# A change to a kernel

A Trainium2 kernel in raw Bass. Each change is traced through the code before it is run; then its result is given, and at the end why.

## The inputs

From the reference program:

~~~python
D_MODEL = 1024
BATCH = 1
SEQ = 512
DEPTH = 1
N_FOURIER_GROUPS = 4
FOURIER_GROUP_DIM = 128
FOURIER_WIDTH = N_FOURIER_GROUPS * FOURIER_GROUP_DIM
DIL_PATTERNS = ((128, 1), (512, 4), (2048, 16))
N_DIL_GROUPS = 3
HEADS_PER_DIL_GROUP = 4
DIL_HEAD_DIM = 64
DIL_HEADS = N_DIL_GROUPS * HEADS_PER_DIL_GROUP
DIL_WIDTH = DIL_HEADS * DIL_HEAD_DIM
DIL_OUT_WIDTH = HEADS_PER_DIL_GROUP * DIL_HEAD_DIM
MEM_LEN = 256
MEM_HEADS = 4
MEM_HEAD_DIM = 128
MEM_WIDTH = MEM_HEADS * MEM_HEAD_DIM
N_BRANCHES = 3
COL_A_END = FOURIER_WIDTH
COL_B_END = COL_A_END + 3 * DIL_WIDTH
COL_C_END = COL_B_END + MEM_WIDTH
COL_TOTAL = COL_C_END + N_BRANCHES * D_MODEL
REL_BUCKETS = 32
REL_MAX_DIST = 1024
PEER_HEADS = 8
PEER_KEYS = 128
PEER_EXPERTS = PEER_KEYS * PEER_KEYS
PEER_QUERY_DIM = 128
PEER_HALF = PEER_QUERY_DIM // 2
PEER_TOPK = 16
PEER_CHUNK = 128
ALPHA = (2.0 * DEPTH) ** 0.25
BETA = (8.0 * DEPTH) ** -0.25
LN_EPS = 1e-5
NEG_INF = -1e30
_drawn_inputs = setup_inputs
def setup_inputs(seed: int = 0) -> dict:
    key = jax.random.key(seed)
    ks = jax.random.split(key, 24)
    f32 = jnp.float32
    def nrm(k, shape, scale):
        return jax.random.normal(k, shape, f32) * scale
    return {
        "x": nrm(ks[0], (BATCH, SEQ, D_MODEL), 1.0),
        "mem": nrm(ks[1], (BATCH, MEM_LEN, D_MODEL), 1.0),
        "rel_bias": nrm(ks[2], (REL_BUCKETS, DIL_HEADS), 0.5),
        "ln0_g": 1.0 + nrm(ks[3], (D_MODEL,), 0.02),
        "ln0_b": nrm(ks[4], (D_MODEL,), 0.02),
        "w_in": nrm(ks[5], (DEPTH, D_MODEL, COL_TOTAL), D_MODEL ** -0.5),
        "b_in": nrm(ks[6], (DEPTH, COL_TOTAL), 0.02),
        "w_a": nrm(ks[7], (DEPTH, FOURIER_WIDTH, D_MODEL), FOURIER_WIDTH ** -0.5),
        "w_b": nrm(ks[8], (DEPTH, DIL_OUT_WIDTH, D_MODEL), DIL_OUT_WIDTH ** -0.5),
        "w_c": nrm(ks[9], (DEPTH, MEM_WIDTH, D_MODEL), MEM_WIDTH ** -0.5),
        "w_mem_kv": nrm(ks[10], (DEPTH, D_MODEL, 2 * MEM_WIDTH), D_MODEL ** -0.5),
        "w_o": nrm(ks[11], (DEPTH, D_MODEL, D_MODEL), BETA * D_MODEL ** -0.5),
        "ln1_g": 1.0 + nrm(ks[12], (DEPTH, D_MODEL), 0.02),
        "ln1_b": nrm(ks[13], (DEPTH, D_MODEL), 0.02),
        "w_pq": nrm(ks[14], (DEPTH, D_MODEL, PEER_HEADS * PEER_QUERY_DIM), D_MODEL ** -0.5),
        "sub_keys1": nrm(ks[15], (DEPTH, PEER_KEYS, PEER_HALF), PEER_HALF ** -0.5),
        "sub_keys2": nrm(ks[16], (DEPTH, PEER_KEYS, PEER_HALF), PEER_HALF ** -0.5),
        "u_tab": nrm(ks[17], (DEPTH, PEER_EXPERTS, D_MODEL), D_MODEL ** -0.5),
        "v_tab": nrm(ks[18], (DEPTH, PEER_EXPERTS, D_MODEL), BETA),
        "ln2_g": 1.0 + nrm(ks[19], (DEPTH, D_MODEL), 0.02),
        "ln2_b": nrm(ks[20], (DEPTH, D_MODEL), 0.02),
    }
def setup_inputs(seed=0):
    import zlib
    import numpy as np
    out = dict(_drawn_inputs(seed))
    spreads = {}
    factors = {'b_in': 3.191, 'ln2_g': 2.836, 'ln2_b': 2.949}
    for name, (base, spread) in spreads.items():
        noise = np.random.default_rng([zlib.crc32(name.encode()), seed]).standard_normal(out[name].shape)
        drawn = base * np.exp(spread * noise) if base else spread * noise
        out[name] = __import__('jax').numpy.asarray(drawn.astype(out[name].dtype))
    for name, factor in factors.items():
        out[name] = (out[name] * factor).astype(out[name].dtype)
    return out
~~~

## The kernel

This version passes the check below. Parts that the changes do not touch are left out, as marked.

~~~python
from contextlib import ExitStack
import math
import numpy as np
import concourse.bass as bass
from concourse import mybir
F32 = mybir.dt.float32
F32R = mybir.dt.float32r
F16 = mybir.dt.float16
U32 = mybir.dt.uint32
U16 = mybir.dt.uint16
I32 = mybir.dt.int32
ALU = mybir.AluOpType
ACT = mybir.ActivationFunctionType
AX = mybir.AxisListType
P = 128
D = 1024
SEQ = 512
TILES = SEQ // P
EVEN, ODD = SEQ // 2 + 1, SEQ // 2 - 1
GT = 2
GW = GT * P
DK = D // P
MEM = 256
CHUNK = 256
RING = 4
LATE_RING = 3
BANKS = 8
BUCKETS = 32
DIL_HEADS = 4
HD = 64
DELTAS = 2 * P
TABLES = 2 * TILES - 1 + 2
BETA_CUTS = [0, 512, 1024, 1536, 1792, 2048, 2304]
BETA_GROUP = [0, 0, 0, 0, 1, 2]
SCALE_B = HD ** -0.5
SCALE_C = 128 ** -0.5
ALPHA = 2.0 ** 0.25
EPS = 1e-5
RSQRT_GUESS = float(0x5F3759DF)
HEADS = 8
TOPK = 16
KEYS = 128
LOWEST = -3.0e38
GROUPS = ((0,), (1, 2, 3))
WIDTHS = tuple(len(tiles) * P for tiles in GROUPS)
GATHER = (0, 1)
DENSE = (2, 3)
DN = len(DENSE) * HEADS
GN = len(GATHER) * HEADS
STEPS = DN + GN
ROWS = 5
TAB_RING = 3
KEY_ROWS = KEYS
CHUNKS = 2
CW = KEYS // CHUNKS
BT = 8
BI = 4
BATCHES = GW // BT
LAG = TOPK + 9
PAIRS_IN = GN * TOPK + LAG
TOP_AT = 6
GATE_UP = 2.0 ** 15
ACT_LAG = 2
YO_PAIRS, TAIL_PAIRS = 54, 64
TOP_PAIRS = 42
NORM_PAIRS = 6
REST_PAIRS = 13
SHARE_AFTER = 5
STEP_PAIR = 2
TOP_ROWS, TOP_COLS = 4, 4
CANDS = TOP_ROWS * TOPK + (TOPK - TOP_ROWS) * TOP_COLS
KEY_BITS, ROW_BITS = 7, 11
X_PAIRS = (9, 0)
V_PAIRS = (92, PAIRS_IN - TAIL_PAIRS - NORM_PAIRS - TOP_PAIRS - REST_PAIRS - sum(X_PAIRS) - 92)
SUM_FROM = TAIL_PAIRS + NORM_PAIRS + TOP_PAIRS + REST_PAIRS - LAG
SUMMED = range(SUM_FROM, SUM_FROM + X_PAIRS[0])
KEPT = 2 * BT
GRP = 8
GATED_LAG = 4
AHEAD = 4
LAST = 3
WIDE_FROM = 66
FAST = range(71, KEYS - LAST, 2)
HIGH_AHEAD, LOW_AHEAD = 3, 2
LATE_LAG = 6
OUT_CHUNKS = D // CHUNK
AHEAD_AT = {BATCHES // 8 + k * BATCHES // AHEAD: k for k in range(AHEAD)}
FIRST_STEPS = 4
TOP_PAIR = {40: 4, 80: 6, 108: 8, 134: 10, 166: 12, 198: 14}
YO_UNITS = 24
DOTS_UNTIL = 7
HELD, EXP_AT = 48, 51
TOP_FROM, TOP_END = 0, 56
BACK_AT = KEYS - 8
ZA, QK, VV, QC, GA = range(0, 2), range(2, 8), range(8, 11), range(11, 13), range(13, 25)
SPLIT = list(ZA) + list(QK) + list(QC)
HALF_K = DK // 2
SPLIT_X = 2 * TILES + 2
PAIRS = TILES * DIL_HEADS
BRANCH_ORDER = [(2 * jj + i, b) for jj in range(DK // 2) for b in range(3) for i in range(2)]
BRANCH_AT = {key: n for n, key in enumerate(BRANCH_ORDER)}
SIGS = 4
EARLY_GATES = 2
EARLY_NEXT = 1
EXTRA = 2
def tail_pairs(n):
    if n < YO_UNITS:
        if n < DOTS_UNTIL:
            return LAG * (n + 1) // DOTS_UNTIL
        return min(YO_PAIRS, LAG + (YO_PAIRS - LAG) * (n + 1 - DOTS_UNTIL) // (YO_UNITS - 2 - DOTS_UNTIL))
    return min(TAIL_PAIRS, YO_PAIRS + (n + 1 - YO_UNITS))
def chunk_pairs(c):
    return TAIL_PAIRS + NORM_PAIRS + TOP_PAIRS + REST_PAIRS + (X_PAIRS[0] + V_PAIRS[0] if c else 0)
def x_pairs(c, b):
    return chunk_pairs(c) + X_PAIRS[c] * b // BATCHES
def v_pairs(c, i):
    return x_pairs(c, BATCHES) + V_PAIRS[c] * i // CW
def by_vector(n):
    return n - max(0, min(n, SUMMED.stop) - SUMMED.start)
class Units:
    def __init__(self):
        self.index, self.bank, self.reader, self.ordinal, self.before = {}, {}, {}, {}, {}
        self.emptied = {"act": 0, "dve": 0}
        self.owner = [None] * BANKS
        self.turn = 0
    def add(self, key, reader, bank=None, width=1):
        if bank is None and width == 2:
            self.turn = (self.turn + self.turn % 2) % BANKS
            bank, self.turn = self.turn, (self.turn + 2) % BANKS
        if bank is None:
            bank, self.turn = self.turn, (self.turn + 1) % BANKS
        self.before[key] = {self.owner[b] for b in range(bank, bank + width)} - {None}
        for b in range(bank, bank + width):
            self.owner[b] = key
        self.index[key], self.bank[key], self.reader[key] = len(self.index), bank, reader
        self.emptied[reader] += 1
        self.ordinal[key] = self.emptied[reader]
def gate_units(g):
    gates = []
    for n in range(0, len(BRANCH_ORDER), 2):
        two = BRANCH_ORDER[n:n + 2]
        gates += [(("G", g, j, b), "act") for j, b in two] + [(("Yo", g, j, b), "dve") for j, b in two]
    return gates
def out_units(g):
    return [(("WO", g, c, r), "dve") for c in range(4) for r in range(len(GROUPS[g]))]
def score_units(g, n):
    return [(("SC", g, n), "act")]
def score_tiles(g):
    return DENSE + GROUPS[1][0:1] if g else GROUPS[0]
def query_units(g):
    out = [(("h1T", tile, q), "act") for tile in GROUPS[g] for q in range(2)]
    for n in range(HEADS):
        out.append((("Q", g, n), "act"))
        if n >= 1:
            out += score_units(g, n - 1)
    return out + score_units(g, HEADS - 1)
def tail_units():
    first, second = gate_units(0), gate_units(1)
    return (first + out_units(0) + second[:EARLY_NEXT] + query_units(0) + second[EARLY_NEXT:] + out_units(1)
            + query_units(1))
def dense_units():
# ... lines 162 to 170 left out
    for e in range(KEYS):
        out.append((("V", e), None))
        if CW + AHEAD + e < KEYS:
            out.append((("S", CW + AHEAD + e), "act"))
    return out
def plan():
# ... lines 177 to 223 left out
    for key, reader in dense_units():
        if key[0] == "S":
            u.add(key, reader, bank=key[1] % 2 + (6 if CW <= key[1] < CW + AHEAD else 0))
        elif key[0] == "X":
            u.add(key, reader, bank=2 + 2 * (key[1] % 2), width=2)
        elif key[0] == "ET":
            u.add(key, reader, bank=6 + key[1])
    return u
def chunk_of(key):
    what, g = key[0:2]
    if what == "h1T":
        return None
    if what == "G":
        return "in", GA[0] + 4 * key[3] + key[2] // 2, g
    if what == "Yo":
        return "abc"[key[3]], key[2] // 2, g
    if what == "WO":
        return "o", key[2], g
    return ("pq", key[2] // 2, g) if what == "Q" else None
def chunk_plan():
    c = []
    for n in range(4):
        c.append((("kv", n), ("kT", 2 * n + 1) if n < 2 else ("vm", n - 2, 1)))
    for n in list(ZA) + list(QK):
        c.append((("in", n), ("z", 2 * n + 1)))
    for n in QC:
# ... lines 250 to 253 left out
    for key, _ in tail_units():
        if chunk_of(key) is not None:
            final[chunk_of(key)] = key
    c += list(final.items())
    late = next(i for i, (key, _) in enumerate(c) if key == ("in", GA[0], 1))
    out, loads = [], {}
    held = {RING + j: ("S0", PAIRS - 1) for j in range(EXTRA)}
    for i, (key, last) in enumerate(c):
        if i < late:
            slot = i % RING
        elif i < late + EXTRA:
            slot = RING + i - late
        else:
            slot = (i - late - 1) % LATE_RING
        loads[slot] = loads.get(slot, 0) + 1
        out.append((key, last, slot, held.get(slot), 16 * loads[slot]))
        held[slot] = last
    return out, late
def build(nc, x, mem, rel_bias, ln0_g, ln0_b, w_in, b_in, w_a, w_b, w_c, w_mem_kv, w_o,
          ln1_g, ln1_b, w_pq, sub_keys1, sub_keys2, u_tab, v_tab, ln2_g, ln2_b,
          c_onehot, c_mask, c_chan, c_cos, c_sin, u_cols, out):
    beta_dram = nc.dram_tensor("beta_rows", [DIL_HEADS * TABLES, DELTAS], F32).ap()
    beta_copies = nc.dram_tensor("beta_copies", [DIL_HEADS * TABLES, P, DELTAS], F32).ap()
    gates_kept = nc.dram_tensor("gates_kept", [CW // GRP, P, GW // KEPT, GRP * KEPT], F32).ap()
    h_kept = nc.dram_tensor("h_kept", [P, GT * D], F32).ap()
    tile_rows = lambda t: t[0].rearrange("(m r) d -> r m d", r=TILES)
    x_rows, out_rows = tile_rows(x), tile_rows(out)
    units, (chunks, late) = plan(), chunk_plan()
    chunk_at = {c[0]: c for c in chunks}
    ctx = ExitStack()
    with ctx:
        def sb(name, shape, dt=F32):
            return ctx.enter_context(nc.sbuf_tensor(name, shape, dt))
        def sem(name):
            return ctx.enter_context(nc.semaphore(name))
        K = 256
        def parts_at(name, kb, size, k):
            with nc.sbuf_tensor(f"below_{name}", [P, kb * K], F32), nc.sbuf_tensor(name, [P, size * K], F32R) as t:
                return t[:].rearrange("p (k n) -> p k n", k=k)
        hT_high = [parts_at(f"hT_high{kb}", kb, 8, 4) for kb in (32, 178)]
        hT_low = parts_at("hT_low", 90, 16, DK)
        w_high = [[parts_at(f"w_high{kb}", kb, 4, 4) for kb in halves]
                  for halves in ((66, 70), (130, 134), (84, 152), (60, 156))]
        v_high = parts_at("v_high", 178, 8, 2)
        v_low = parts_at("v_low", 144, 24, 2 * TAB_RING)
        a_high = parts_at("a_high", 100, 4, 4)
        a_low = parts_at("a_low", 170, 4, 4)
        w_low = [parts_at(f"w_low{slot}", kb, 8, DK) for slot, kb in enumerate((40, 48, 162, 170))]
        arena = sb("arena", [P, 186 * K])
        def at(kb, size):
            return arena[:, kb * K:(kb + size) * K]
        h = at(0, 16).rearrange("p (r d) -> p r d", r=TILES)
        hT = at(16, 16).rearrange("p (k s) -> p k s", k=DK)
        gains = at(32, 8).rearrange("p (a d) -> p a d", a=2)
        slot01 = at(40, 16).rearrange("p (s k n) -> p s k n", s=2, k=DK)
        o_0 = at(56, 5).rearrange("p (k s) -> p k s", k=10)
        merged = at(66, 12).rearrange("p (k s) -> p k s", k=DK)
        sig = at(78, 6).rearrange("p (b s) -> p b s", b=SIGS)
        part = at(84, 3).rearrange("p (b s) -> p b s", b=2)
        qT = at(61, 3).rearrange("p (b s) -> p b s", b=2)
        scores = [at(170, 16).rearrange("p (s k) -> p s k", s=GN), at(88, 16).rearrange("p (s k) -> p s k", s=DN)]
        u_ring = at(104, 4 * ROWS).rearrange("p (j d) -> p j d", j=ROWS)
        v_ring = at(124, 4 * ROWS).rearrange("p (j d) -> p j d", j=ROWS)
        ut_ring = at(144, 4 * TAB_RING).rearrange("p (j k e) -> p j k e", j=TAB_RING, k=DK)
        vt_ring = at(156, 4 * TAB_RING).rearrange("p (j d) -> p j d", j=TAB_RING)
        acts = at(40, 64).rearrange("p (e t) -> p e t", e=CW)
        y_acc = hT[:, :, 0:P]
        ahead = hT[:, :, P:2 * P].rearrange("p (e r) t -> p e r t", e=AHEAD)
        onehots = arena[:, 8 * K:16 * K].bitcast(F16)
        hots = onehots.rearrange("p (b g x e t) -> p b g x e t", b=2, g=BT // BI, x=2, t=BI)
        hotg_1 = sb("hotg_1", [P, 2 * KEYS * BT], F16)
        hotg = [t.rearrange("p (g i e t) -> p g i e t", g=BT // BI, i=2, t=BI)
                for t in (vt_ring[:, TAB_RING - 1, :].bitcast(F16), hotg_1[:])]
        kept = at(170, 8).rearrange("p (j e t) -> p j e t", j=2, t=KEPT)
        gates_back = [t.rearrange("p (q e t) -> p q e t", e=GRP, t=KEPT) for t in (at(8, 8), at(170, 8))]
        slot23 = at(162, 16).rearrange("p (s k n) -> p s k n", s=2, k=DK)
        slot45 = at(124, 16).rearrange("p (s k n) -> p s k n", s=2, k=DK)
        o_1 = at(146, 15).rearrange("p (k s) -> p k s", k=10)
# ... lines 332 to 352 left out
        KK = sb("KK", [P, 2 * P])
# ... lines 354 to 386 left out
        ps = ctx.enter_context(nc.psum_tensor("ps", [P, BANKS, 512], F32))
# ... lines 388 to 403 left out
        u_used, v_used = sem("u_used"), sem("v_used")
        ut_landed = [sem(f"ut_landed{j}") for j in range(TAB_RING)]
        vt_landed = [sem(f"vt_landed{j}") for j in range(2 * TAB_RING)]
        vt_used = sem("vt_used")
        expert_ready, best_ready, gate_ready = sem("expert_ready"), sem("best_ready"), sem("gate_ready")
        logits_ready, exps_ready = sem("logits_ready"), sem("exps_ready")
# ... lines 410 to 413 left out
        gates_landed, regated = [sem(f"gates_landed{j}") for j in range(2)], sem("regated")
        h_out, h_in, h_scaled = sem("h_out"), sem("h_in"), sem("h_scaled")
        out_ready, out_stored = sem("out_ready"), sem("out_stored")
        v_high_ready, v_low_ready = sem("v_high_ready"), sem("v_low_ready")
        y_full = sem("y_full")
        def bank(key, lo=0, hi=512):
            return ps[:, units.bank[key], lo:hi]
        def two_banks(key, lo, hi):
            b = units.bank[key]
            return ps[:, b:b + 2, :].rearrange("p a b -> p (a b)")[:, lo:hi]
        def wait_full(eng, key):
            eng.wait_ge(full, units.index[key] + 1)
        def wait_done(eng, key):
            eng.wait_ge(emptied[units.reader[key]], units.ordinal[key])
        def tokens(g):
            return slice(GROUPS[g][0] * P, GROUPS[g][0] * P + WIDTHS[g])
        def attended_of(r):
            return o[0] if r == 0 else o[1][:, :, (r - 1) * P:r * P]
        def query(g, n):
            return qT[:, (g * HEADS + n) % 2, 0:WIDTHS[g]]
        def score_of(s):
            g, i = divmod(s, DN)
            return scores[g][:, i, :]
        def v_turn(e):
            if e < WIDE_FROM:
                return e % TAB_RING, e // TAB_RING, e - TAB_RING
            turn, j = divmod(e - WIDE_FROM, 2 * TAB_RING)
            if j >= TAB_RING:
                return j, turn, e - 2 * TAB_RING if turn else None
            return j, WIDE_FROM // TAB_RING + turn, e - 2 * TAB_RING if turn else e - TAB_RING
        def v_place(e):
            j = v_turn(e)[0]
            return vt_ring[:, j, :] if j < TAB_RING else ut_ring[:, j - TAB_RING].rearrange("p k e -> p (k e)")
        def v_parts(e):
            j = v_turn(e)[0]
            return v_high[:, FAST.index(e) % 2, :], v_low[:, j + TAB_RING if j < TAB_RING else j - TAB_RING, :]
        def a_parts(e):
            return a_high[:, FAST.index(e) % 4, :], a_low[:, FAST.index(e) % 4, :]
        def act_slot(e):
            return e if e < CW else e - CW - AHEAD
        def landed_at(n):
            return 16 * (n // ROWS + 1)
        def ring_place(slot):
            return (slot01, slot23, slot45)[slot // 2][:, slot % 2]
        def split_chunk(n):
            slot = chunk_at["in", n][2]
            high = w_high[1 + n if n in ZA else (n - QK[0]) % 2 if n in QK else n - QC[0] + 2]
            return high, slot01[:, slot] if slot < 2 else slot23[:, slot - 2], w_low[slot]
        def quads(ap):
            return ap.rearrange("p (a b) -> p a b", a=4)
        block = ctx.enter_context(nc.Block())
        @block.sync
        def _(sp):
            row = lambda a: a.rearrange("(a n) -> a n", a=1).broadcast_to([P, D])
            sp.dma_start(mem_sb, mem[0].rearrange("(m p) d -> p m d", p=P)).then_inc(mem_in, 16)
            def load(i):
                key, _, slot, before, _ = chunks[i]
                what, n = key[0:2]
                if before is not None:
                    wait_full(sp, before)
                dst = ring_place(slot)
                w = {"kv": w_mem_kv, "in": w_in, "a": w_a, "b": w_b, "c": w_c, "o": w_o, "pq": w_pq}[what]
                sp.dma_start(dst[:, 0:w.shape[2], :], w[n]).then_inc(ring_in[slot], 16)
            load(0)
            load(1)
            for r in range(TILES):
                sp.dma_start(h[:, r, :], x_rows[r]).then_inc(x_in, 16)
            for i in range(2, 8):
                load(i)
# ... lines 483 to 498 left out
            for i in range(EXTRA):
                load(late + i)
            for i in list(range(late - 4, late)) + list(range(late + EXTRA, len(chunks))):
                load(i)
            wait_full(sp, ("Yo", 1, DK - 1, 2))
            def u_table(e):
                if e >= TAB_RING:
                    wait_full(sp, ("S", e - TAB_RING))
                sp.dma_start(ut_ring[:, e % TAB_RING], u_cols[e]).then_inc(ut_landed[e % TAB_RING], 16)
            def v_table(e):
                j, _, before = v_turn(e)
                if before is None:
                    wait_full(sp, ("S", KEYS - 1))
                elif before >= 0:
                    sp.wait_ge(vt_used, before + 1)
                sp.dma_start(v_place(e), v_tab[0, e * KEYS:(e + 1) * KEYS, :]).then_inc(vt_landed[j], 16)
            for e in range(TAB_RING):
                u_table(e)
            sp.wait_ge(h1_ready, TILES)
# ... lines 518 to 520 left out
            wait_full(sp, ("Q", 1, HEADS - 1))
            for e in range(TAB_RING - 1):
                v_table(e)
            for e in range(TAB_RING, CW + TAB_RING):
                u_table(e)
            for q in range(GW // KEPT):
# ... lines 527 to 529 left out
                for b in range(q * KEPT // BT, (q + 1) * KEPT // BT):
                    if b in AHEAD_AT:
                        u_table(CW + AHEAD_AT[b] + TAB_RING)
            wait_full(sp, ("X", BATCHES - 1))
            v_table(TAB_RING - 1)
            def gates_in(j):
                if j >= 2:
                    sp.wait_ge(regated, j - 1)
                sp.dma_start(gates_back[j % 2].rearrange("p q e t -> p q (e t)"), gates_kept[j]).then_inc(gates_landed[j % 2], 16)
            for j in range(2):
                sp.wait_ge(gates_out[j], 16 * (GW // KEPT // 2))
            for e in range(TAB_RING, KEYS):
                if e == BACK_AT:
                    sp.wait_ge(u_used, GN * TOPK)
                    sp.wait_ge(h_out, 16)
                    sp.dma_start(h_back, h_kept.rearrange("p (r d) -> p r d", r=GT)).then_inc(h_in, 16)
                v_table(e)
                if CW + AHEAD + e < KEYS:
                    u_table(CW + AHEAD + e)
                if e < 2 + TAB_RING:
                    gates_in(e - TAB_RING)
                elif e % GRP == GRP - 1 and 2 * GRP < e < CW + 2:
                    gates_in(e // GRP)
            for n, t in enumerate(GATHER):
# ... lines 554 to 589 left out
            def u_row(s, k):
                n = s * TOPK + k
                if n >= ROWS:
                    pool.wait_ge(u_used, n - ROWS + 1)
                nc.gpsimd.indirect_dma_start(
                    out=u_ring[:, n % ROWS, :], out_offset=None, in_=u_tab[0],
                    in_offset=bass.IndirectOffsetOnAxis(ap=experts[:, s, k:k + 1], axis=0)
                    ).then_inc(u_landed[n % ROWS], 16)
            def v_row(s, k):
                n = s * TOPK + k
                if n >= ROWS:
                    if n - ROWS in SUMMED:
                        pool.wait_ge(v_summed, n - ROWS - SUMMED.start + 1)
                    else:
                        pool.wait_ge(v_used, by_vector(n - ROWS) + 1)
                nc.gpsimd.indirect_dma_start(
                    out=v_ring[:, n % ROWS, :], out_offset=None, in_=v_tab[0],
                    in_offset=bass.IndirectOffsetOnAxis(ap=experts[:, s, k:k + 1], axis=0)
                    ).then_inc(v_landed[n % ROWS], 16)
# ... lines 609 to 619 left out
        def _(pe):
            def begin(key):
                for k in sorted(units.before[key], key=lambda k: units.index[k]):
                    wait_done(pe, k)
            def chunk(key):
                _, _, slot, _, value = chunk_at[key]
                pe.wait_ge(ring_in[slot], value)
                return ring_place(slot)
            def mm(dst, lhsT, rhs, start, stop):
                return nc.tensor.matmul(dst, lhsT, rhs, start=start, stop=stop, skip_group_check=True)
            def product(key, dst, pairs):
                begin(key)
                for n, (lhsT, rhs) in enumerate(pairs):
                    last = mm(dst, lhsT, rhs, n == 0, n == len(pairs) - 1)
                last.then_inc(full, 1)
            def transposes(key, srcs):
                begin(key)
                for n, src in enumerate(srcs):
                    last = nc.tensor.transpose(bank(key, n * P, (n + 1) * P), src, ident[:])
                last.then_inc(full, 1)
# ... lines 640 to 669 left out
            def split_terms(n, k):
                high, _, low = split_chunk(n // 2)
                cols = slice((n % 2) * P, (n % 2 + 1) * P)
                w_h, w_l, x_h, x_l = high[k // HALF_K][:, k % HALF_K, cols], low[:, k, cols], \
                    hT_high[k // HALF_K][:, k % HALF_K, :], hT_low[:, k, :]
                return (w_h, x_l), (w_h, x_h), (w_l, x_h)
            def project_by_halves(n):
                key = ("z", n)
                begin(key)
                for half in (1, 0):
                    pe.wait_ge(split_ready, SPLIT_X + 2 if n // 2 else SPLIT_X // (1 + half))
                    for k in range(HALF_K * half, HALF_K * (half + 1)):
                        for i, (w, x) in enumerate(split_terms(n, k)):
                            last = mm(bank(key), w, x, half == 1 and k == HALF_K and i == 0,
                                      half == 0 and k == HALF_K - 1 and i == 2)
                last.then_inc(full, 1)
# ... lines 686 to 707 left out
            def project_split(n):
                pe.wait_ge(split_ready, SPLIT_X + 2 * SPLIT.index(n // 2))
                product(("z", n), bank(("z", n)), [term for k in range(DK) for term in split_terms(n, k)])
            for n in list(range(4, 16)) + list(range(22, 26)):
                project_split(n)
            wait_done(pe, ("z", 25))
            def raw_scores(i):
                r, hd = divmod(i, DIL_HEADS)
                key = ("S0", i)
                begin(key)
                rows = slice(HD * (hd % 2), HD * (hd % 2) + HD)
                toks = slice(r * P, (r + 1) * P)
                mm(two_banks(key, 768, 1024), zT[:, 12 + hd, toks], kT[:, hd, :], True, True)
                mm(two_banks(key, 0, 512), zT[rows, hd // 2, toks], zT[rows, 6 + hd // 2, :], True, True)
                for g in (1, 2):
                    last = mm(two_banks(key, 384 + 128 * g, 512 + 128 * g), zT[rows, 2 * g + hd // 2, toks],
                              zT[rows, 6 + 2 * g + hd // 2, toks], True, True)
                last.then_inc(full, 1)
# ... lines 726 to 812 left out
            def table_dots(e):
                key = ("S", e)
                pe.wait_ge(ut_landed[e % TAB_RING], 16 * (e // TAB_RING + 1))
                product(key, bank(key, 0, GW), [(ut_ring[:, e % TAB_RING, k, :], hT[:, k, GW:2 * GW]) for k in range(DK)])
            def scatter(b):
                key = ("X", b)
                pe.wait_ge(hot_ready, b + 1)
                begin(key)
                if b >= 2:
                    pe.wait_ge(spilled, b - 1)
                for t in range(BT):
                    into = ps[:, units.bank[key] + t // BI, t % BI:BI * KEYS:BI]
                    for i in range(2):
                        last = mm(into, hots[:, b % 2, t // BI, 1, :, t % BI], hotg[b % 2][:, t // BI, i, :, t % BI],
                                  i == 0, i == 1)
                last.then_inc(full, 1)
            def weigh(n):
                j = n - SUMMED.start
                if j == 0:
                    for e in range(CW - 2, CW):
                        wait_done(pe, ("S", e))
                pe.wait_ge(v_landed[n % ROWS], landed_at(n))
                pe.wait_ge(diag_ready, j + 1)
                for half in range(2):
                    last = mm(ps[:, half, :], diag[:, j % 2, :], v_ring[:, n % ROWS, half * 512:(half + 1) * 512],
                              j == 0, j == len(SUMMED) - 1)
                last.then_inc(v_summed, 1)
            def gated(e):
                if CW <= e < CW + AHEAD:
                    return ahead[:, e - CW]
                return acts[:, act_slot(e), :].rearrange("p (r t) -> p r t", r=GT)
            def table_sums(e):
# ... lines 845 to 849 left out
                if e in FAST:
                    pe.wait_ge(v_low_ready, 2 * (FAST.index(e) + 1))
                    (v_h, v_l), (a_h, a_l) = v_parts(e), a_parts(e)
                    for r in range(GT):
                        toks = slice(r * P, (r + 1) * P)
                        for half in range(2):
                            cols = slice(half * 512, (half + 1) * 512)
                            for a, v in ((a_h, v_l), (a_h, v_h), (a_l, v_h)):
                                last = mm(y_ps[:, r, cols], a[:, toks], v[:, cols], False, False)
                    last.then_inc(vt_used, 1)
                    return
                pe.wait_ge(vt_landed[v_turn(e)[0]], 16 * (v_turn(e)[1] + 1))
                for r in range(GT):
                    for half in range(2):
                        last = table_sum(e, r, half)
                last.then_inc(vt_used, 1)
            def table_sum(e, r, half):
                return mm(y_ps[:, r, half * 512:(half + 1) * 512], gated(e)[:, r],
                          v_place(e)[:, half * 512:(half + 1) * 512], e == 0, e == KEYS - 1)
            def last_sums():
                for e in range(KEYS - LAST, KEYS):
                    pe.wait_ge(vt_landed[v_turn(e)[0]], 16 * (v_turn(e)[1] + 1))
                for r in range(GT):
                    for half in range(2):
                        for e in range(KEYS - LAST, KEYS):
                            last = table_sum(e, r, half)
                        last.then_inc(y_full, 1)
# ... lines 877 to 897 left out
        def _(sca):
            done = emptied["act"]
            def take(key, dst, src, func=ACT.Copy, **kw):
                wait_full(sca, key)
                nc.scalar.activation(dst, src, func, **kw).then_inc(done, 1)
            for m in range(2):
# ... lines 904 to 907 left out
            def high_weights(n):
                _, _, slot, _, value = chunk_at["in", n]
                sca.wait_ge(ring_in[slot], value)
                high, whole, _ = split_chunk(n)
                for half in (1, 0):
                    nc.scalar.activation(high[half], whole[:, HALF_K * half:HALF_K * (half + 1), :], ACT.Copy
                                         ).then_inc(high_ready, 1)
            def high_inputs(r, half):
                wait_done(sca, ("h0T", r, half))
                nc.scalar.activation(hT_high[half][:, :, r * P:(r + 1) * P],
                                     hT[:, HALF_K * half:HALF_K * (half + 1), r * P:(r + 1) * P], ACT.Copy
                                     ).then_inc(high_ready, 1)
# ... lines 920 to 924 left out
            take(("bT",), bT[:], bank(("bT",), 0, 50))
            wait_done(sca, ("bT",))
            for r in range(TILES):
                for q in range(2):
                    take(("h0T", r, q), hT[:, 4 * q:4 * q + 4, r * P:(r + 1) * P], quads(bank(("h0T", r, q))))
                high_inputs(r, 1)
            sca.wait_ge(h0_ready, TILES)
            for r in range(TILES):
                high_inputs(r, 0)
            high_weights(ZA[1])
            for n in range(4):
                take(("z", n), zaT[:, n, :], bank(("z", n)), ACT.Identity, bias=bT[:, n:n + 1])
            for n in list(range(4, 16)) + list(range(22, 26)):
                place = n - 4 if n < 16 else n - 10
                take(("z", n), zT[:, place, :], bank(("z", n)), ACT.Identity, bias=bT[:, n:n + 1])
            def exps(i):
                sca.wait_ge(nm_ready, i + 1)
                if i >= 2:
                    wait_full(sca, ("T1", i - 2))
                key = ("S0", i)
                nc.scalar.activation(prob[:, i % 2, 0:768], prob[:, i % 2, 0:768], ACT.Exp, scale=SCALE_B,
                                     bias=nm[:, i % 2, 0:1], accum_out=sums[:, i % 2, 0:1]).then_inc(exp_ready, 1)
                nc.scalar.activation(prob[:, i % 2, 768:1024], two_banks(key, 768, 1024), ACT.Exp, scale=SCALE_C,
                                     bias=nm[:, i % 2, 1:2], accum_out=sums[:, i % 2, 1:2]).then_inc(done, 1)
            exps(0)
            for i in range(PAIRS):
                if i + 1 < PAIRS:
                    exps(i + 1)
                if i >= 2:
                    wait_full(sca, ("O", i - 2))
                take(("T0", i), probT[:, i % 2, 0:4, :], quads(bank(("T0", i))))
            def tail_unit(key):
                what, g = key[0:2]
                if what == "G":
                    j, b = key[2:]
                    at_n = BRANCH_AT[j, b]
                    if at_n >= SIGS or g >= 1:
                        wait_done(sca, ("Yo", g - (at_n < SIGS)) + BRANCH_ORDER[at_n - SIGS])
                    n = 2 * GA[0] + 8 * b + j
                    take(key, sig[:, at_n % SIGS, 0:WIDTHS[g]], bank(key, 0, WIDTHS[g]), ACT.Sigmoid, bias=bT[:, n:n + 1])
                elif what == "h1T":
                    tile, q = key[1:]
                    take(key, hT[:, 4 * q:4 * q + 4, tile * P:(tile + 1) * P], quads(bank(key)))
                elif what == "Q":
                    n = key[2]
                    if n >= 2:
                        wait_full(sca, score_units(g, n - 2)[-1][0])
                    elif g >= 1:
                        wait_full(sca, score_units(g - 1, HEADS - 2 + n)[-1][0])
                    take(key, query(g, n), bank(key, 0, WIDTHS[g]))
                elif what == "SC":
                    n = key[2]
                    halves = two_banks(key, 0, 1024).rearrange("p (x k) -> p x k", x=2)
                    if g == 1:
                        wait_full(sca, key)
                        for r in range(GT):
                            nc.scalar.activation(scores[1][:, r * HEADS + n, :].rearrange("p (x k) -> p x k", x=2),
# ... lines 982 to 985 left out
            def gates_of(s):
                sca.wait_ge(best_ready, s // STEP_PAIR + 1)
                nc.scalar.activation(gate[:, s, :], best[:, s, :], ACT.Exp, bias=neg_max[:, s:s + 1],
                                     accum_out=gate_sum[:, s:s + 1]).then_inc(gate_ready, 1)
            def activate(s):
                sca.wait_ge(u_used, (s + 1) * TOPK)
                nc.scalar.activation(act[:, s % 2, :], dots[:, s % 2, :], ACT.Gelu).then_inc(act_ready, 1)
            def after_pairs(lo, hi):
                for p in range(lo, hi):
                    s, k = divmod(p, TOPK)
                    if k == TOPK - 1 and s < GN:
                        activate(s)
                    if p in TOP_PAIR:
                        for s in range(TOP_PAIR[p], TOP_PAIR[p] + STEP_PAIR):
                            gates_of(s)
            def table_acts(e):
                if CW <= e < CW + AHEAD:
                    take(("S", e), ahead[:, e - CW],
                         bank(("S", e), 0, GW).rearrange("p (r t) -> p r t", r=GT), ACT.Gelu)
                    return
                if e >= CW:
                    sca.wait_ge(vt_used, act_slot(e) + 1)
                take(("S", e), acts[:, act_slot(e), :], bank(("S", e), 0, GW), ACT.Gelu)
            def diagonal(n):
                j, (s, k) = n - SUMMED.start, divmod(n, TOPK)
                sca.wait_ge(coef_ready, s + 1)
                if j >= 2:
                    sca.wait_ge(v_summed, j - 1)
                nc.scalar.activation(diag[:, j % 2, :], ident[:], ACT.Copy, scale=coef[:, s % 2, k:k + 1]
                                     ).then_inc(diag_ready, 1)
            def spill(b):
                key, (q, i) = ("X", b), divmod(b, KEPT // BT)
                wait_done(sca, key)
                if q >= 2:
                    sca.wait_ge(gates_out[q % 2], 16 * (q // 2))
                bk = units.bank[key]
                nc.scalar.activation(kept[:, q % 2, :, i * BT:(i + 1) * BT].rearrange("p e (k t) -> p k e t", k=2),
                                     ps[:, bk:bk + 2, 4 * CW:8 * CW].rearrange("p k (e t) -> p k e t", t=4),
                                     ACT.Copy).then_inc(spilled, 1)
            def high_parts(e):
                f, (j, turn, _) = FAST.index(e), v_turn(e)
                sca.wait_ge(vt_landed[j], 16 * (turn + 1))
                if f >= 2:
                    sca.wait_ge(vt_used, FAST[f - 2] + 1)
                nc.scalar.activation(v_parts(e)[0], v_place(e), ACT.Copy).then_inc(v_high_ready, 1)
                sca.wait_ge(regated, (e - CW) // GRP + 1)
                nc.scalar.activation(a_parts(e)[0], acts[:, act_slot(e), :], ACT.Copy).then_inc(v_high_ready, 1)
            tail, n = tail_units(), 0
            for key, reader in tail:
                if reader == "act":
                    tail_unit(key)
                elif key[1] == 1:
                    if n == 1:
                        for s in range(FIRST_STEPS):
                            gates_of(s)
                    if n >= 3:
                        after_pairs(tail_pairs(n - 3), tail_pairs(n - 2))
                    n += 1
            after_pairs(tail_pairs(n - 3), TAIL_PAIRS + NORM_PAIRS)
            top_pairs = lambda e: TAIL_PAIRS + NORM_PAIRS + min(TOP_PAIRS, max(0, e - TOP_FROM) * TOP_PAIRS // (TOP_END - TOP_FROM))
            rest_pairs = lambda e: top_pairs(CW) + REST_PAIRS * max(0, e - TOP_END) // (CW - TOP_END)
            for e in range(CW):
                if e == EXP_AT:
                    sca.wait_ge(logits_ready, 1)
                    nc.scalar.activation(gate[:, GN:STEPS, :], gate[:, GN:STEPS, :], ACT.Exp).then_inc(exps_ready, 1)
                table_acts(e)
                after_pairs(top_pairs(e), top_pairs(e + 1))
                after_pairs(rest_pairs(e), rest_pairs(e + 1))
            after_pairs(rest_pairs(CW), chunk_pairs(0))
            for b in range(BATCHES):
                spill(b)
                if b in AHEAD_AT:
                    table_acts(CW + AHEAD_AT[b])
                after_pairs(x_pairs(0, b), x_pairs(0, b + 1))
                for p in range(x_pairs(0, b), x_pairs(0, b + 1)):
                    diagonal(p - LAG)
            for c in range(CHUNKS):
                for i in range(CW):
                    if c + 1 < CHUNKS and CW + AHEAD + i < KEYS:
                        table_acts(CW + AHEAD + i)
                    lag = LATE_LAG if c else ACT_LAG
                    if c * CW + i + HIGH_AHEAD in FAST and c:
                        high_parts(c * CW + i + HIGH_AHEAD)
                    after_pairs(v_pairs(c, max(0, i - lag)), v_pairs(c, max(0, i + 1 - lag)))
                after_pairs(v_pairs(c, CW - lag), v_pairs(c, CW))
            sca.wait_ge(h_in, 16)
            nc.scalar.activation(h_back, h_back, ACT.Copy, scale=ALPHA).then_inc(h_scaled, 1)
        @block.vector
        def _(dve):
            done = emptied["dve"]
            class Chain:
                def __init__(self, base):
                    self.base, self.n = base, 0
                def value(self):
                    return self.base + self.n
                def add(self, *ins):
                    for x in ins:
                        x.then_inc(dve_step, 1)
                        self.n += 1
                def wait(self):
                    dve.wait_ge(dve_step, self.value())
                def link(self, *ins):
                    self.add(*ins)
                    self.wait()
            c = Chain(0)
            def column_stats(x, i, j, parts):
                width = D // parts
                c.add(nc.vector.bn_stats(stats[:, i, j, :], x[:, j * width:(j + 1) * width]))
# ... lines 1094 to 1110 left out
            def normalised(x, r, cols, ready):
                c.link(nc.vector.scalar_tensor_tensor(
                    out=x[:, cols], in0=x[:, cols], scalar=moments[:, r, 0:1], in1=gains[:, 0, cols],
                    op0=ALU.subtract, op1=ALU.mult))
                nc.vector.scalar_tensor_tensor(
                    out=x[:, cols], in0=x[:, cols], scalar=rs[:, 4, r:r + 1], in1=gains[:, 1, cols],
                    op0=ALU.mult, op1=ALU.add).then_inc(ready, 1)
            def layer_norm(x, tiles, landed, value, ready):
                for i, r in enumerate(tiles):
                    for j in range(2):
                        column_stats(x(r), i, j, 2)
                c.wait()
                inverse_deviations(tiles, 2)
                dve.wait_ge(landed, value)
                for r in tiles:
                    normalised(x(r), r, slice(0, D), ready)
            h_tile = lambda r: h[:, r, :]
            dve.wait_ge(x_in, 16 * TILES)
            layer_norm(h_tile, list(range(TILES)), gain_in, 32, h0_ready)
            wait_full(dve, ("KK",))
            dve.wait_ge(consts, 7)
            nc.vector.tensor_copy(KK[0:HD, 0:P], bank(("KK",), 0, P)[0:HD])
            nc.vector.tensor_copy(KK[HD:P, P:2 * P], bank(("KK",), 0, P)[HD:P]).then_inc(done, 1)
            def split(x, high, low):
                c.link(nc.vector.tensor_copy(high, x))
                nc.vector.tensor_tensor(low, x, high.bitcast(F32), ALU.subtract).then_inc(split_ready, 1)
            def split_weights(n):
                _, _, slot, _, value = chunk_at["in", n]
                dve.wait_ge(ring_in[slot], value)
                if QK[2] <= n <= QK[-1]:
                    wait_full(dve, ("z", 2 * (n - 2) + 1))
                high, whole, low = split_chunk(n)
                for i in range(2):
                    rows = slice(4 * i, 4 * i + 4)
                    split(whole[:, rows, :], high[i], low[:, rows, :])
            def low_weights(n, half, highs):
                high, whole, low = split_chunk(n)
                rows = slice(HALF_K * half, HALF_K * (half + 1))
                dve.wait_ge(high_ready, highs)
                nc.vector.tensor_tensor(low[:, rows, :], whole[:, rows, :], high[half].bitcast(F32), ALU.subtract
                                        ).then_inc(split_ready, 1)
            def low_inputs(r, half, highs):
                rows, toks = slice(HALF_K * half, HALF_K * (half + 1)), slice(r * P, (r + 1) * P)
                dve.wait_ge(high_ready, highs)
                nc.vector.tensor_tensor(hT_low[:, rows, toks], hT[:, rows, toks],
                                        hT_high[half][:, :, toks].bitcast(F32), ALU.subtract
                                        ).then_inc(split_ready, 1)
# ... lines 1158 to 1215 left out
            def normalise(i):
                wait_done(dve, ("S0", i))
                dve.wait_ge(exp_ready, i + 1)
                c.link(nc.vector.reciprocal(rinv[:, i % 2, :], sums[:, i % 2, :]))
                nc.vector.tensor_scalar(prob[:, i % 2, 0:768], prob[:, i % 2, 0:768], rinv[:, i % 2, 0:1], None,
                                        ALU.mult)
                nc.vector.tensor_scalar(prob[:, i % 2, 768:1024], prob[:, i % 2, 768:1024], rinv[:, i % 2, 1:2],
                                        None, ALU.mult).then_inc(prob_ready, 1)
            def take_attended(i):
                r, hd = divmod(i, DIL_HEADS)
                key = ("O", i)
                wait_full(dve, key)
                rows = slice(HD * (hd % 2), HD * (hd % 2) + HD)
                nc.vector.tensor_copy(attended_of(r)[rows, 4 + hd // 2, :], bank(key, 0, P)[rows])
                nc.vector.tensor_copy(attended_of(r)[:, 6 + hd, :], bank(key, P, 2 * P)).then_inc(done, 1)
# ... lines 1231 to 1287 left out
            def first_norm(g):
                c.wait()
                inverse_deviations(list(GROUPS[g]), OUT_CHUNKS)
                dve.wait_ge(gain_in, 64)
                for r in GROUPS[g]:
                    normalised(h_tile(r), r, slice(0, D), h1_ready)
# ... lines 1294 to 1369 left out
            def logits():
                mine = slice(GN, STEPS)
                c.wait()
                raw = keys_raw.rearrange("p n x k -> p (n x k)")
                c.link(nc.vector.tensor_scalar(raw, raw, KEYS - 1, None, ALU.bitwise_and))
                c.add(nc.vector.tensor_copy(keys_of.rearrange("p x n k -> p n x k"), keys_raw))
                nc.vector.tensor_tensor(gate[:, mine, :], best[:, mine, :],
                                        best[:, mine, 0:1].broadcast_to([P, DN, TOPK]), ALU.subtract
                                        ).then_inc(logits_ready, 1)
            def shares():
                mine = slice(GN, STEPS)
                dve.wait_ge(exps_ready, 1)
                c.link(nc.vector.tensor_reduce(gate_sum[:, mine], gate[:, mine, :], AX.X, ALU.add))
                c.link(nc.vector.reciprocal(gate_inv[:, mine], gate_sum[:, mine]))
                nc.vector.tensor_tensor(gate[:, mine, :], gate[:, mine, :],
                                        gate_inv[:, mine].unsqueeze(2).broadcast_to([P, DN, TOPK]), ALU.mult
                                        ).then_inc(shares_ready, 1)
# ... lines 1387 to 1403 left out
            def dot(s, k):
                n = s * TOPK + k
                if k == 0 and s >= 2:
                    dve.wait_ge(act_ready, s - 1)
                dve.wait_ge(u_landed[n % ROWS], landed_at(n))
                row = u_ring[:, n % ROWS, :]
                nc.vector.tensor_tensor_reduce(row, row, h[:, GATHER[s // HEADS], :], 1.0, 0.0, ALU.mult, ALU.add,
                                               dots[:, s % 2, k:k + 1]).then_inc(u_used, 1)
            def coefficient(s):
                dve.wait_ge(gate_ready, s + 1)
                c.link(nc.vector.reciprocal(gate_inv[:, s:s + 1], gate_sum[:, s:s + 1]))
                dve.wait_ge(act_ready, s + 1)
                read = [n for n in SUMMED if n // TOPK <= s - 2]
                if read:
                    dve.wait_ge(diag_ready, len(read))
                nc.vector.scalar_tensor_tensor(
                    out=coef[:, s % 2, :], in0=gate[:, s, :], scalar=gate_inv[:, s:s + 1],
                    in1=act[:, s % 2, :], op0=ALU.mult, op1=ALU.mult).then_inc(coef_ready, 1)
                dve.wait_ge(coef_ready, s + 1)
            def weigh(s, k):
                n = s * TOPK + k
                dve.wait_ge(v_landed[n % ROWS], landed_at(n))
                row = v_ring[:, n % ROWS, :].rearrange("p (a b) -> p a b", a=DK)
                by = coef[:, s % 2, k:k + 1]
                if n % (HEADS * TOPK) == 0:
                    nc.vector.tensor_scalar(y_acc, row, by, None, ALU.mult).then_inc(v_used, 1)
                else:
                    dve.wait_ge(v_used, by_vector(n))
                    nc.vector.scalar_tensor_tensor(out=y_acc, in0=row, scalar=by, in1=y_acc, op0=ALU.mult,
                                                   op1=ALU.add).then_inc(v_used, 1)
            def gathered_norm(i):
                t = GATHER[i]
                dve.wait_ge(v_used, by_vector((i + 1) * HEADS * TOPK))
                parts_of = h[:, t, :].rearrange("p (a b) -> p a b", a=DK)
                c.link(nc.vector.scalar_tensor_tensor(out=parts_of, in0=parts_of, scalar=ALPHA, in1=y_acc,
                                                      op0=ALU.mult, op1=ALU.add))
                layer_norm(h_tile, [t], ln2_in, 32, out_ready)
# ... lines 1441 to 1458 left out
            def take_spread(b):
                key = ("X", b)
                wait_full(dve, key)
                if b == 0:
                    wait_done(dve, ("S", CW - 1))
                mine = acts[:, :, b * BT:(b + 1) * BT].rearrange("p e (k t) -> p k e t", k=2)
                bk = units.bank[key]
                nc.vector.tensor_tensor(mine, ps[:, bk:bk + 2, 0:4 * CW].rearrange("p k (e t) -> p k e t", t=4),
                                        mine, ALU.mult).then_inc(done, 1)
            def low_parts(e):
                f = FAST.index(e)
                (v_h, v_l), (a_h, a_l) = v_parts(e), a_parts(e)
                dve.wait_ge(v_high_ready, 2 * (f + 1))
                nc.vector.tensor_tensor(v_l, v_place(e), v_h.bitcast(F32), ALU.subtract).then_inc(v_low_ready, 1)
                mine = acts[:, act_slot(e), :]
                nc.vector.tensor_tensor(a_l, mine, a_h.bitcast(F32), ALU.subtract).then_inc(v_low_ready, 1)
            def regate(j):
                wait_done(dve, ("S", CW + (j + 1) * GRP - 1))
                dve.wait_ge(gates_landed[j % 2], 16 * (j // 2 + 1))
                n = AHEAD if j == 0 else 0
                if j == 0:
                    for r in range(GT):
                        mine = ahead[:, :, r].rearrange("p e (q t) -> p q e t", t=KEPT)
                        nc.vector.tensor_tensor(mine, mine, gates_back[0][:, r * P // KEPT:(r + 1) * P // KEPT, 0:AHEAD],
                                                ALU.mult)
                at = act_slot(CW + j * GRP + n)
                mine = acts[:, at:at + GRP - n, :].rearrange("p e (q t) -> p q e t", t=KEPT)
                nc.vector.tensor_tensor(mine, mine, gates_back[j % 2][:, :, n:GRP], ALU.mult).then_inc(regated, 1)
# ... lines 1487 to 1544 left out
def t5_bucket(rel):
    half, exact = BUCKETS // 2, BUCKETS // 4
    n = np.abs(rel)
    nf = np.maximum(n, 1).astype(np.float32)
    large = exact + (np.log(nf / exact) / np.float32(math.log(1024 / exact)) * (half - exact)).astype(np.int32)
    return np.where(rel > 0, half, 0) + np.where(n < exact, n, np.minimum(large, half - 1))
# ... lines 1551 to 1579 left out
_INS = ["x", "mem", "rel_bias", "ln0_g", "ln0_b", "w_in", "b_in", "w_a", "w_b", "w_c", "w_mem_kv", "w_o",
        "ln1_g", "ln1_b", "w_pq", "sub_keys1", "sub_keys2", "u_tab", "v_tab", "ln2_g", "ln2_b"]
def by_chunk(w):
    rows, cols = w.shape[1:]
    return np.ascontiguousarray(w[0].reshape(rows // P, P, cols // CHUNK, CHUNK).transpose(2, 1, 0, 3))
def kernel(**inputs):
# ... lines 1586 to 1594 left out
    for name, a in {**given, **chunked, **shape_constants(), "u_cols": u_cols}.items():
        arrays[f"in_{name}_dram"] = a
        args[name] = nc.dram_tensor(f"in_{name}_dram", a.shape, _mybir.dt.from_np(a.dtype), kind="ExternalInput").ap()
    args["out"] = nc.dram_tensor("out_0_dram", (1, SEQ, D), F32, kind="ExternalOutput").ap()
# ... lines 1599 to 1602 left out
~~~

## The check

Each version is built for the chip and then run in the instruction-level simulator with its race detector on. The run must end, and the outputs must be finite and agree with the reference within bounds. A version can fail by a data race, a semaphore race, a deadlock, NaN or inf, wrong values, a read of memory that it has not written, or a refusal by the build. The simulator fills memory that was never written with NaN and refuses most reads of bytes that still belong to an earlier tile.

## Change 1, to the kernel above

~~~diff
--- before.py
+++ after.py
@@ -80,7 +80,10 @@
 AHEAD = 4
 LAST = 3
 WIDE_FROM = 66
-FAST = range(71, KEYS - LAST, 2)
+DENSE_FROM = 92
+FAST = list(range(71, DENSE_FROM, 2)) + list(range(DENSE_FROM, KEYS - LAST))
+SPARSE = FAST.index(DENSE_FROM)
+HIGH_PLACES = 4
 HIGH_AHEAD, LOW_AHEAD = 3, 2
 LATE_LAG = 6
 OUT_CHUNKS = D // CHUNK
@@ -295,6 +298,7 @@
         w_high = [[parts_at(f"w_high{kb}", kb, 4, 4) for kb in halves]
                   for halves in ((66, 70), (130, 134), (84, 152), (60, 156))]
         v_high = parts_at("v_high", 178, 8, 2)
+        v_high_wide = [parts_at(f"v_high_wide{kb}", kb, 8, 2) for kb in (40, 48)]
         v_low = parts_at("v_low", 144, 24, 2 * TAB_RING)
         a_high = parts_at("a_high", 100, 4, 4)
         a_low = parts_at("a_low", 170, 4, 4)
@@ -446,7 +450,9 @@
             return vt_ring[:, j, :] if j < TAB_RING else ut_ring[:, j - TAB_RING].rearrange("p k e -> p (k e)")
         def v_parts(e):
             j = v_turn(e)[0]
-            return v_high[:, FAST.index(e) % 2, :], v_low[:, j + TAB_RING if j < TAB_RING else j - TAB_RING, :]
+            f = FAST.index(e)
+            high = v_high[:, f % 2, :] if f < SPARSE else v_high_wide[(f - SPARSE) % HIGH_PLACES // 2][:, (f - SPARSE) % 2, :]
+            return high, v_low[:, j + TAB_RING if j < TAB_RING else j - TAB_RING, :]
         def a_parts(e):
             return a_high[:, FAST.index(e) % 4, :], a_low[:, FAST.index(e) % 4, :]
         def act_slot(e):
@@ -1025,8 +1031,12 @@
             def high_parts(e):
                 f, (j, turn, _) = FAST.index(e), v_turn(e)
                 sca.wait_ge(vt_landed[j], 16 * (turn + 1))
-                if f >= 2:
+                if 2 <= f < SPARSE:
                     sca.wait_ge(vt_used, FAST[f - 2] + 1)
+                elif SPARSE <= f < SPARSE + HIGH_PLACES:
+                    sca.wait_ge(vt_used, CW + AHEAD + 4 * HIGH_PLACES)
+                elif f >= SPARSE + HIGH_PLACES:
+                    sca.wait_ge(vt_used, FAST[f - HIGH_PLACES] + 1)
                 nc.scalar.activation(v_parts(e)[0], v_place(e), ACT.Copy).then_inc(v_high_ready, 1)
                 sca.wait_ge(regated, (e - CW) // GRP + 1)
                 nc.scalar.activation(a_parts(e)[0], acts[:, act_slot(e), :], ACT.Copy).then_inc(v_high_ready, 1)
~~~

### Trace

1. The hunks, in order.
   - Hunk 1: `FAST` becomes a list, `list(range(71, 92, 2)) + list(range(92, 125))`. It adds `SPARSE = FAST.index(92)` and `HIGH_PLACES = 4`.
   - Hunk 2: `v_high_wide` is two 8 KiB F32R views at kb 40 and kb 48.
   - Hunk 3: `v_parts` picks the high half from `v_high` when `f < SPARSE`, and otherwise from the wide places. `v_low` indexing and `a_parts` (not in the diff) keep their form.
   - Hunk 4: in `high_parts`, the ACT wait on `vt_used` becomes one of three waits depending on f.

2. Numbers for hunk 1. The odd entries 71, 73, ..., 91 are 11 values at f = 0..10, so `SPARSE` = 11. Dense entries 92..124 are f = 11..43. `in` and `.index` work on a list. `LAST` = 3 keeps 125..127 for `last_sums`, and 124 is the final split entry. ACT, DVE and PE find the counts `2 * (f + 1)` from the same list, so the counts on `v_high_ready` and `v_low_ready` agree wherever the split functions are called once per FAST entry in order. The DVE caller of `low_parts` is in the left-out lines; nothing printed contradicts that.

3. Hunk 2: what do kb 40..55 hold? `acts = at(40, 64)` gives slot s the 1 KiB at kb 40 + s, so the wide places cover slots 0..15. `act_slot(e)` is e below 64 and e - 68 from 68 up. These slots therefore last hold e = 68..83. The view uses `parts_at`, which allocates under a name and leaves the context, exactly an aliased address; no space grows.

4. Hunk 3: the place index. `(f - SPARSE) % HIGH_PLACES // 2` groups left to right as `((f - 11) % 4) // 2`. f = 11 gives [0][0], 12 gives [0][1], 13 gives [1][0], 14 gives [1][1], 15 gives [0][0] again. Each place is [P, 1024] F32R, matching `v_place(e)`. The ACT copy SBUF to SBUF and the F32R matmul operand have the same form as `v_high`. Four places with period 4 are consistent.

5. Is the first write to the wide places late enough? For f = 11..14, `sca.wait_ge(vt_used, CW + AHEAD + 4 * HIGH_PLACES)` is 64 + 4 + 16 = 84. `table_sums` increments `vt_used` once for each e, and matmuls complete in program order, so 84 means that sums 0..83 are finished. Slots 0..15 end with e = 83. DVE reads of those slots in `low_parts` (e up to 83) come before the sum through `v_low_ready`, and ACT's own reads come earlier on its FIFO queue, with the same 84 reached through those sums. The wide overlay closes on that wait. For f >= 15, `vt_used >= FAST[f - 4] + 1` frees the same place: f = 15 (e = 96) waits for 93, the end of sum 92, the right user.

6. Does `v_low` survive consecutive entries? `v_low` starts at kb 144 in 4 KiB pieces. j = 0 gives piece 3 at kb 156, which is `vt_ring[0]`; j = 3 gives piece 0 at kb 144, which is `ut_ring[0]`. The low part is written in place over the loaded table, so its reuse is governed by the load, which waits for sum e - 6 through `before`. No conflict between neighbours.

7. The other buffers indexed by f: `a_high[:, FAST.index(e) % 4, :]` and `a_low[:, FAST.index(e) % 4, :]`. The same `high_parts` call writes `a_parts(e)[0]`, so the `vt_used` wait there has also been guarding them. Place f % 4 was last used by FAST[f - 4]. The old wait for FAST[f - 2] implied sum FAST[f - 4] as well. Does the new wait of 84 for f = 11..14 still imply it?
   - f = 11, e = 92: previous user FAST[7] = 85, needs `vt_used >= 86`.
   - f = 12, e = 93: FAST[8] = 87, needs 88.
   - f = 13, e = 94: FAST[9] = 89, needs 90.
   - f = 14, e = 95: FAST[10] = 91, needs 92.
   The value 84 is below all four, so another wait has to cover the gap.

8. The candidate is `sca.wait_ge(vt_landed[j], 16 * (turn + 1))`, since SP's `v_table(e)` waits on `vt_used` before it issues the load. `v_turn(92)`: divmod(26, 6) = (4, 2), before = 86, so SP waited for 87, which covers 86. f = 11 closes. `v_turn(93)`: (4, 3), before = 87, wait 88; f = 12 closes exactly. `v_turn(94)`: (4, 4), before = 88, wait 89. That proves sum 88 done, but sum 89 is needed. `v_turn(95)`: (4, 5), before = 89, wait 90. That proves sum 89 done, but 91 is needed. f = 13 and f = 14 stay open.

9. Other orders that could cover f = 13 and 14.
   - `regated, (e - CW) // GRP + 1` is 4 for both 94 and 95. `regate(3)` waits for `S` units and `gates_landed`; the matching `gates_in(3)` is issued at e = 31. Nothing near sum 89.
   - `table_acts` with its `vt_used` wait runs only while c = 0, up to `act_slot` 59, so at most 60.
   - `after_pairs` in c = 1 waits for `u_used`, raised by DVE `dot`, which depends on gathered rows and `act_ready`, not on `vt_used`.
   - ACT's earlier calls f = 11 and 12 know at most 88.
   - `low_parts` waits only for `v_high_ready`, so DVE's write of `a_low` inherits the same gap.
   - Lines 845 to 849 are PE's side and can delay PE, not ACT. The DVE schedule in lines 1487 to 1544 is left out; no printed line there waits for `vt_used`.

10. Consequence for f = 13. Once sum 88 is complete and table 94 has landed, ACT may copy into `a_high` place 1 while PE's sum 89 still reads place 1 as `a_h` in `for a, v in ((a_h, v_l), (a_h, v_h), (a_l, v_h))`. For f = 14, place 2 is still wanted by sum 91, two sums beyond the proven point of 89. The engines are independent and synchronise only through semaphores, as the Trainium skill's architecture page says, so this read and write are unordered. A slow PE would give wrong values too; in a typical run the load latency may hide that, but not the missing order.

11. Deadlock check. High part e = 96 on ACT waits for sum 92; sum 92 needs `low_parts(92)`, which needs only ACT's call four iterations before. The distance in e is 4, as under the old stride of 2 entries. ACT's `LATE_LAG` of 6 iterations stays below the nine-pair gap between the end of a step's dots and its coefficient. No cycle appears.

12. Weighing. The wide places, their index, the 84 for the overlay and the reuse wait are sound. What fails is the shared guard: at the changeover from stride 2 to stride 1, the replacement wait frees the `v_high_wide` bytes but no longer frees `a_high` and `a_low` for e = 94 and 95. The missing order holds on every schedule, since it is a matter of semaphores; altered values are only possible. The forecast is a data race on `a_high` (ACT write against PE read), with `a_low` (DVE against PE) beside it.

Verdict before the run: it fails with a data race (chance of passing: 10 in 100).

### Result

The version failed with a data race.

~~~text
RaceCondition: Single-core race (core 0)
WRITE(a_high) without proper synchronization with prior op READ(a_high) which is DVE instruction #2085, but this WRITE is only synchronized with DVE instructions through #2080.
Prior Instruction I-13127 : DVE TensorTensor out=[dt.float32r@a_low_set+256:[[1024, 128], [1, 256]]] in=[dt.float32@arena_set+15616:[[47616, 128], [1, 256]], dt.float32@a_high_set+256:[[1024, 128], [1, 256]]] op=AluOpType.subtract  update:S[v_low_ready]++1
Current Instruction I-9365 : ACT Activation wait:S[regated]>=4 out=[dt.float32r@a_high_set+256:[[1024, 128], [1, 256]]] in=[dt.float32@arena_set+16896:[[47616, 128], [1, 256]], 0, 1, 0] func=ActivationFunctionType.Copy  update:S[v_high_ready]++1
~~~

## Trying a fix

Step 8 found this fault for f = 13. Offset 256 is place 1; the write reads arena 16896, slot 26, e = 94, and the prior DVE read uses 15616, slot 21, e = 89. For e = 94 and 95 `high_parts` must wait for sums 89 and 91.

~~~diff
--- before.py
+++ after.py
@@ -1034,7 +1034,5 @@
                 if 2 <= f < SPARSE:
                     sca.wait_ge(vt_used, FAST[f - 2] + 1)
-                elif SPARSE <= f < SPARSE + HIGH_PLACES:
-                    sca.wait_ge(vt_used, CW + AHEAD + 4 * HIGH_PLACES)
-                elif f >= SPARSE + HIGH_PLACES:
+                elif f >= SPARSE:
                     sca.wait_ge(vt_used, FAST[f - HIGH_PLACES] + 1)
                 nc.scalar.activation(v_parts(e)[0], v_place(e), ACT.Copy).then_inc(v_high_ready, 1)
~~~

For f = 11 to 14 the wait becomes 86, 88, 90 and 92. Each exceeds the 84 that frees slots 0 to 15, and each covers the PE sum and the DVE subtraction that used the same `a_high` and `a_low` place. ACT waits at iteration 92 for sum 91, whose parts were issued earlier, so no cycle appears. No space is added. The remaining risk is a left-out user of kb 40 to 55 late in the kernel. Chance of passing: 88 in 100.

The patched version passed the check.

The pass confirms that waits of 86, 88, 90 and 92 order the changeover; it was not run on a chip. The patch cures the fault, `a_low` included. It gives up some overlap: for f = 13 and 14 the `v_high_wide` copy now waits too, though only the `a_parts` places need it. The forecast's "whose parts were issued earlier" rests on the left-out DVE schedule. No other printed place needs mending.

## Why change 1 failed

A place that other engines read may be rewritten only after a wait that each of those earlier readers precedes. The code's counts give that rule, and the Trainium skill's architecture page its ground: engines synchronise only through semaphores, and unsynchronised access is a real hazard. Before the change, `FAST[f - 2] + 1` protected these places, since it implied the use four entries back. A run on the chip could give wrong values (not run).

The trace in hindsight. Steps 7 and 8 decided it.

Step 10 paired ACT's write with PE's read of sum 89. The message names an earlier reader of the same place, DVE's `low_parts(89)`; PE's read is unordered as well, though not named.

Step 6 is false in one case: the load "waits for sum e - 6 through `before`". For e = 71, `v_turn` gives `before` None and the load waits for `("S", KEYS - 1)`. The conflict verdict is unaffected.

The failing run settles f = 13. f = 14 (90 proven, 92 needed) and the `a_low` overwrite follow from the same count but were not reported; the patched version has neither. Steps 2 and 9 leaned on the unprinted DVE schedule.

To carry over. When a wait on a reuse count is replaced to suit one buffer, list every buffer whose rewriting relied on that wait, by the same function or by another engine that waits for it (here `a_low`, written by `low_parts`), and recompute for each, over the changeover entries, the count its previous readers need.
